# A change to a kernel

A Trainium2 kernel in raw Bass. Each change is traced through the code before it is run; then its result is given, and at the end why.

## The inputs

From the reference program:

~~~python
D_MODEL = 1024
BATCH = 1
SEQ = 256
DEPTH = 2
HEAD_DIM = 64
GROUP_HEADS = 4
GROUP_WIDTH = GROUP_HEADS * HEAD_DIM
N_GROUPS = 4
MIX_WIDTH = N_GROUPS * GROUP_WIDTH
ROPE_THETA = 10000.0
EPS = 1e-6
Q_BLOCK = 128
NEG = -1e30
MLA_Q_RANK = 192
MLA_KV_RANK = 128
MLA_NOPE = 64
MLA_ROPE = 32
MLA_V = 64
MLA_QK = MLA_NOPE + MLA_ROPE
SWA_KV_HEADS = 2
WINDOW = 128
MOBA_BLOCK = 256
MOBA_TOPK = 3
D_FF = 2816
CONV_WIDTH = 3
PLE_DIM = 256
SB_COLS = 3 * GROUP_WIDTH
MLA_COLS = MLA_Q_RANK + MLA_KV_RANK + MLA_ROPE
SWA_COLS = GROUP_WIDTH + 2 * SWA_KV_HEADS * HEAD_DIM
MOBA_COLS = 3 * GROUP_WIDTH
OFF_SB = 0
OFF_MLA = OFF_SB + SB_COLS
OFF_SWA = OFF_MLA + MLA_COLS
OFF_MOBA = OFF_SWA + SWA_COLS
N_IN = OFF_MOBA + MOBA_COLS
kernel_name = 'hybrid_parallel_head_groups_block'
_drawn_inputs = setup_inputs
def setup_inputs(seed: int = 0) -> dict:
    key = jax.random.key(seed)
    ks = jax.random.split(key, 32)
    f32 = jnp.float32
    def nrm(k, shape, fan_in):
        return jax.random.normal(k, shape, f32) * (fan_in ** -0.5)
    def gain(k, shape):
        return 1.0 + 0.05 * jax.random.normal(k, shape, f32)
    L = DEPTH
    return {
        'x': jax.random.normal(ks[0], (BATCH, SEQ, D_MODEL), f32),
        'p': jax.random.normal(ks[1], (DEPTH, BATCH, SEQ, PLE_DIM), f32),
        'positions': jnp.tile(jnp.arange(SEQ, dtype=jnp.int32)[None, :], (BATCH, 1)),
        'attn_norm': gain(ks[2], (L, D_MODEL)),
        'w_in': nrm(ks[3], (L, D_MODEL, N_IN), D_MODEL),
        'mla_q_norm': gain(ks[4], (L, MLA_Q_RANK)),
        'mla_w_uq': nrm(ks[5], (L, MLA_Q_RANK, GROUP_HEADS * MLA_QK), MLA_Q_RANK),
        'mla_kv_norm': gain(ks[6], (L, MLA_KV_RANK)),
        'mla_w_ukv': nrm(ks[7], (L, MLA_KV_RANK, GROUP_HEADS * (MLA_NOPE + MLA_V)), MLA_KV_RANK),
        'mla_q_gain': gain(ks[8], (L, MLA_QK)),
        'mla_k_gain': gain(ks[9], (L, MLA_QK)),
        'swa_q_gain': gain(ks[10], (L, HEAD_DIM)),
        'swa_k_gain': gain(ks[11], (L, HEAD_DIM)),
        'swa_sinks': 0.5 * jax.random.normal(ks[12], (L, GROUP_HEADS), f32),
        'moba_q_gain': gain(ks[13], (L, HEAD_DIM)),
        'moba_k_gain': gain(ks[14], (L, HEAD_DIM)),
        'group_norm': gain(ks[15], (L, MIX_WIDTH)),
        'w_o': nrm(ks[16], (L, MIX_WIDTH, D_MODEL), MIX_WIDTH * 2 * DEPTH),
        'ffn_norm': gain(ks[17], (L, D_MODEL)),
        'w_up': nrm(ks[18], (L, D_MODEL, 2 * D_FF), D_MODEL),
        'conv_w': nrm(ks[19], (L, CONV_WIDTH, 2 * D_FF), CONV_WIDTH),
        'conv_b': 0.01 * jax.random.normal(ks[20], (L, 2 * D_FF), f32),
        'w_down': nrm(ks[21], (L, D_FF, D_MODEL), D_FF * 2 * DEPTH),
        'ple_proj': nrm(ks[22], (L, PLE_DIM, D_MODEL), PLE_DIM * 2 * DEPTH),
        'ple_gate': nrm(ks[23], (L, D_MODEL, D_MODEL), D_MODEL),
    }
def setup_inputs(seed=0):
    import zlib
    import numpy as np
    out = dict(_drawn_inputs(seed))
    spreads = {}
    factors = {'mla_q_norm': 4.667,
     'mla_q_gain': 4.278,
     'mla_k_gain': 4.526,
     'swa_q_gain': 4.066,
     'swa_k_gain': 4.485,
     'swa_sinks': 64.0,
     'moba_q_gain': 4.8,
     'moba_k_gain': 4.567,
     'conv_b': 8.0}
    for name, (base, spread) in spreads.items():
        noise = np.random.default_rng([zlib.crc32(name.encode()), seed]).standard_normal(out[name].shape)
        drawn = base * np.exp(spread * noise) if base else spread * noise
        out[name] = __import__('jax').numpy.asarray(drawn.astype(out[name].dtype))
    for name, factor in factors.items():
        out[name] = (out[name] * factor).astype(out[name].dtype)
    return out
~~~

## The kernel

This version passes the check below. Parts that the changes do not touch are left out, as marked.

~~~python
from contextlib import ExitStack
import numpy as np
import concourse.bass as bass
from concourse import mybir
F32 = mybir.dt.float32
F32R = mybir.dt.float32r
BF16 = mybir.dt.bfloat16
I32 = mybir.dt.int32
ALU = mybir.AluOpType
ACT = mybir.ActivationFunctionType
AX = mybir.AxisListType
P = 128
D = 1024
SEQ = 256
DEPTH = 2
TT = SEQ // P
KT = D // P
H = 4
HD = 64
GW = H * HD
# ... lines 21 to 23 left out
QR, KVR = 192, 128
NOPE, PE_DIM = 64, 32
QK = NOPE + PE_DIM
# ... lines 27 to 40 left out
S_ALL = S_SINK + H
RING = 3
DEEP = 6
# ... lines 44 to 49 left out
WO_ROWS = [(0, 2), (2, 2), (6, 1), (7, 1), (4, 2)]
GATE_ROWS = [(0, 2), (2, 2), (4, 2), (6, 1), (7, 1)]
U_WO = len(WIN_PARTS)
U_PROJ = U_WO + len(WO_ROWS)
# ... lines 54 to 64 left out
U_AFTER = U_LOOP + 6 * LOOPS
U_GATE = U_AFTER + 2
# ... lines 67 to 70 left out
SLOT = 2048
COLS = ([n * w for _, w, _, n in WIN_PARTS] + [n * D for _, n in WO_ROWS]
# ... lines 73 to 84 left out
RS_MLA, RS_MOBA, RS_SWA = _cols(8), _cols(8), _cols(8)
# ... lines 86 to 88 left out
DENS = [_cols(8) for _ in range(3)]
# ... lines 90 to 93 left out
PER_LAYER = {
    "x_squared": 8, "roots": 12, "hn_ready": 8, "xT_ready": 12, "hT_act": 2, "hT_dve": 2,
# ... lines 96 to 103 stand in the diff
    "wo_done": 3, "x_mid": 4, "tap2": 4 * STEPS, "tap1": 4 * STEPS, "conv_done": 4 * STEPS,
    "silu": STEPS, "prod": STEPS, "g_high": STEPS, "g_low": STEPS, "p_T": 1, "pT_ready": 1,
    "proj_done": 3, "pp_ready": 4, "down_done": 3, "x_mlp": 4, "gate_ready": 3, "sigmoid": 4, "ple_term": 4,
    "x_done": 4, "tables": 1, "sg_landed": 16, "uq_landed": 16, "uq2_landed": 16,
    "ukv_landed": 16, "conv_landed": 16, "p_landed": 16, "ng_landed": 16, "gain_landed": 16,
# ... lines 109 to 114 stand in the diff
AT_START, AT_MIDDLE, AT_GATE = (4, 5, 6, 7), (5, 6, 4, 7), (0, 1, 2, 3)
PROJ_BANKS = (5, 6, 7, 4)
def part_heads(order, part):
    if part == 1:
        return slice(0, H)
    heads = order[part:part + 2]
    return slice(H + heads[0], H + heads[1] + 1, heads[1] - heads[0])
def build(nc, x_in, p_in, positions, w_in, w_uq, w_ukv, norm_gains, small_gains, w_o, w_up,
          conv_rows, w_down, ple_proj, ple_gate, out):
    with ExitStack() as ctx:
        def sb(name, shape, dt=F32):
            return ctx.enter_context(nc.sbuf_tensor(name, shape, dt))
# ... lines 127 to 130 left out
        wl = sb("wl", [P, DEEP, SLOT], F32R)
        wh = sb("wh", [P, RING, SLOT], F32R)
        x = sb("x", [P, TT, D])
        hn = sb("hn", [P, TT, D])
        hT = sb("hT", [P, KT, SEQ])
        hT_h = sb("hT_h", [P, KT, SEQ], F32R)
        hT_l = sb("hT_l", [P, KT, SEQ], F32R)
# ... lines 138 to 141 left out
        sg = sb("sg", [P, S_ALL])
        uq = sb("uq", [P, 2, H * QK])
        ukv = sb("ukv", [P, H * 2 * HD])
# ... lines 145 to 149 left out
        above = sb("above", [P, P], BF16)
# ... lines 151 to 153 left out
        pos_i = sb("pos_i", [P, TT], I32)
        pos_f = sb("pos_f", [P, TT])
        rope_c = sb("rope_c", [P, TT, HD])
        rope_s = sb("rope_s", [P, TT, HD])
# ... lines 158 to 163 left out
        lat = sb("lat", [P, 1536])
# ... lines 165 to 173 stand in the diff
        pb = sb("pb", [P, 1536])
        pt = sb("pt", [P, 1536])
        st = sb("st", [P, ST_ALL])
# ... lines 177 to 183 stand in the diff
        mkv = pr[:, 0].rearrange("p t (h n) -> p t h n", h=H)
# ... lines 185 to 195 left out
        pos_landed = sem("pos_landed")
        out_landed = sem("out_landed")
        consts_made = sem("consts_made")
        rope_step, rope_arg, rope_sin = sem("rope_step"), sem("rope_arg"), sem("rope_sin")
        rope_done = sem("rope_done")
# ... lines 201 to 206 stand in the diff
            t, half = divmod(i, 2)
            return t, slice(half * 512, (half + 1) * 512)
# ... lines 209 to 212 left out
        def unit_done(eng, layer, u, turn=0):
            eng.wait_ge(w_used, turn * 6 + (layer * UNITS + u + 1 + RING))
# ... lines 215 to 222 left out
        def _(sp):
            for t in range(TT):
                sp.dma_start(x[:, t, :], x_in[0, t * P:(t + 1) * P, :]).then_inc(x_landed[t], 16)
            for layer in range(DEPTH):
                base = before(layer)
                def load(src, u, turn=0):
                    slot, k = u % DEEP, src.shape[1]
                    if layer or u >= DEEP:
                        sp.wait_ge(w_used, turn * 6 + (layer * UNITS + u - DEEP + 1 + RING))
                    sp.dma_start(raw[:, slot, 0:COLS[u]].rearrange("p (k n) -> p k n", k=k),
                                 src).then_inc(raw_landed[slot], 16)
                def rows(w, k, n):
# ... lines 235 to 238 left out
                def load_down(s, u, turn=0):
                    load(w_down[layer][bass.ds(s * 256, 256), :].rearrange(
# ... lines 241 to 246 stand in the diff
                for s in range(LOOP_FROM):
# ... lines 248 to 261 left out
            for i in range(4):
                t, c = quarter(i)
                sp.wait_ge(F["x_done"], 4 * (DEPTH - 1) + i + 1)
                sp.dma_start(out[0, t * P:(t + 1) * P, c], x[:, t, c]).then_inc(out_landed, 16)
            sp.wait_ge(out_landed, 16 * 4)
        @block.gpsimd
        def _(pool):
            for t, v in ((neg_half, -0.5), (ident, 0.0), (causal, 0.0), (above, 0.0),
                         (neg_tri, -1.0), (neg_ones, -1.0)):
                pool.memset(t[:], v).then_inc(consts_made, 1)
# ... lines 272 to 274 left out
            last.then_inc(consts_made, 1)
            pool.wait_ge(consts_made, 7)
            for t, op, fill, sign in ((ident, ALU.not_equal, 1.0, 1), (causal, ALU.is_ge, NEG, 1),
                                      (above, ALU.is_gt, NEG, -1), (neg_tri, ALU.is_ge, 0.0, 1)):
                pool.affine_select(out=t[:], in_=t[:], compare_op=op, fill=fill, base=0,
                                   pattern=[[-sign, P]], channel_multiplier=sign
# ... lines 281 to 286 stand in the diff
                ins.then_inc(pool_step, 1)
# ... lines 288 to 293 left out
            for layer in range(DEPTH):
                base = before(layer)
                def low(u, turn=0):
                    slot, n = u % DEEP, COLS[u]
                    pool.wait_ge(h_made, turn * 6 + highs(layer, u))
                    pool.tensor_tensor(wl[:, slot, 0:n], raw[:, slot, 0:n],
                                       wh[:, u % RING, 0:n].bitcast(F32), ALU.subtract
                                       ).then_inc(ffn_l_made, 1)
                def x_root(n, t):
                    pool.wait_ge(F["x_squared"], base["x_squared"] + 4 * n + 2 * t + 2)
# ... lines 304 to 363 left out
                for u in range(U_AFTER, UNITS):
                    low(u)
                if layer + 1 < DEPTH:
                    pool.wait_ge(F["sg_landed"], 16 * (layer + 2))
# ... lines 368 to 386 stand in the diff
                                      accum_out=stat(ST_X + i))
# ... lines 388 to 393 stand in the diff
                    slot, n = u % DEEP, COLS[u]
                    act.wait_ge(raw_landed[slot],
# ... lines 396 to 411 left out
                def copied(dst, src, ready, n, done, **kw):
                    if ready == "unit":
                        unit_done(act, layer, n)
# ... lines 415 to 426 stand in the diff
                        w = (w.stop - w.start) // len(cols)
                        for i, col in enumerate(cols):
                            c = PART_COLS[part].start + i * w
                            act.activation(pb[:, c:c + w],
                                           ps[:, PART_BANKS[part], i * w:(i + 1) * w], ACT.Exp,
                                           bias=stat(NB + col), scale=stat(rs + col),
                                           accum_out=stat(den + col)
                                           ).then_inc(F["probs_ready"], 1)
# ... lines 435 to 443 left out
                def group_mix(n):
                    g = GROUP_ORDER[n]
                    copied(hT_h[:, 2 * g:2 * g + 2, :],
                           ps[:, 7, :].rearrange("p (k n) -> p k n", k=2),
                           "groups_T", n + 1, "mix_ready")
# ... lines 449 to 453 left out
                x_high(0, AT_START)
# ... lines 455 to 465 stand in the diff
                for t in range(TT):
                    act.wait_ge(F["pr_ready"], base["pr_ready"] + t + 1)
# ... lines 468 to 482 stand in the diff
                              ).then_inc(F["ng_landed"], 16)
                if layer + 1 < DEPTH:
                    act.wait_ge(F["hn_ready"], base["hn_ready"] + 4)
                    act.dma_start(ng[:, 0:D], norm_gains[layer + 1, 0:D].partition_broadcast(P)
                                  ).then_inc(F["gain_landed"], 16)
# ... lines 488 to 544 left out
                               ).then_inc(F["squared"], 1)
# ... lines 546 to 553 stand in the diff
                group_mix(0)
                for t in range(TT):
# ... lines 556 to 574 stand in the diff
                def pp_out(n):
                    copied(pp[n], ps[:, PROJ_BANKS[n], :], *(
# ... lines 577 to 579 left out
                for i in range(2):
                    act.wait_ge(F["x_mid"], base["x_mid"] + i + 1)
                    x_square(i).then_inc(F["x_squared"], 1)
                high(U_FFN + 1)
                for i in range(2, 4):
                    act.wait_ge(F["x_mid"], base["x_mid"] + i + 1)
                    x_square(i).then_inc(F["x_squared"], 1)
                pp_out(2)
# ... lines 588 to 594 stand in the diff
                    high(u + 1, turn)
                    if not (isinstance(s, int) and s < 2):
                        act.wait_ge(F["g_low"], base["g_low"] + s - 1)
                    for half in range(2):
                        unit_done(act, layer, this + half, turn)
                        for j in range(2):
                            f = bass.ds(s * 2 + (half * FT + j), 1)
                            act.activation(cv[par][:, 2 * half + j, :],
                                           ps[:, bank + half, j * 256:(j + 1) * 256],
                                           ACT.Identity, bias=conv[:, 3, f],
                                           scale=conv[:, 2, f]).then_inc(F["tap2"], 1)
# ... lines 606 to 626 left out
                for b in range(4):
                    t, c = quarter(b)
                    if b < 3:
                        act.wait_ge(F["gate_ready"], base["gate_ready"] + b + 1)
                    else:
# ... lines 632 to 641 stand in the diff
            pe.wait_ge(consts_made, 12)
            for layer in range(DEPTH):
                base = before(layer)
                def unit(u, turn=0):
                    if u in WHOLE:
                        pe.wait_ge(raw_landed[u % DEEP],
                                   (layer * (UNITS // DEEP) + u // DEEP + 1) * 16)
                    elif u < U_FFN:
                        pe.wait_ge(l_made, lows(layer, u))
                    else:
                        pe.wait_ge(ffn_l_made, turn * 6 + ffn_lows(layer, u))
                    return u % DEEP, u % RING
                def split_product(dst, a_h, a_l, b_h, b_l, start, stop):
                    pe.matmul(dst, a_h, b_h, start=start, stop=False, skip_group_check=True)
# ... lines 656 to 667 stand in the diff
                            mm = pe.matmul(o, hT[:, k, tok], raw[:, slot, c], start=k == 0,
                                           stop=k == KT - 1, skip_group_check=True)
                        else:
                            mm = split_product(o, hT_h[:, k, tok], hT_l[:, k, tok],
                                               wh[:, high, c], wl[:, slot, c], k == 0,
                                               k == KT - 1)
                    if t == TT - 1:
                        mm.then_inc(w_used, 1)
# ... lines 676 to 678 left out
                def project_T(u, bank):
                    slot, high = unit(u)
# ... lines 681 to 714 left out
                def scores(g, q, k, prev_mask, order=PAIRED):
                    def tile_0(heads):
                        for h in heads:
                            o = ps[:, 4, h * P:(h + 1) * P]
                            pe.matmul(o, q(h)[:, 0:P], k(h)[:, 0:P], start=(h == 0), stop=False,
                                      skip_group_check=True)
                            mm = pe.matmul(o, ident_b[:], causal[:], start=False, stop=True,
                                           skip_group_check=True)
                        return mm
                    def tile_1(heads, bank):
                        for i, h in enumerate(heads):
                            o = ps[:, bank, i * 256:(i + 1) * 256]
                            pe.matmul(o, q(h)[:, P:SEQ], k(h)[:, 0:SEQ], start=(i == 0),
                                      stop=False, skip_group_check=True)
                            if prev_mask is not None:
                                pe.matmul(o[:, 0:P], ident_b[:], prev_mask[:], start=False,
                                          stop=True, skip_group_check=True)
# ... lines 732 to 740 stand in the diff
                    for part, used in enumerate((2, 6, 8)):
# ... lines 742 to 747 left out
                def pv(g, v, bank, order=PAIRED):
                    for part in range(PARTS):
                        pe.wait_ge(F["pt_ready"], base["pt_ready"] + PARTS * g + part + 1)
# ... lines 751 to 756 left out
                        for i, h in enumerate(order[part:part + 2]):
                            for k in range(TT):
                                c = PART_COLS[part].start + i * 256 + k * P
                                mm = pe.matmul(ps[:, bank, 256 + h * HD:256 + (h + 1) * HD],
# ... lines 761 to 772 stand in the diff
                pe.wait_ge(F["xT_low"], base["xT_low"] + 4)
                project_T(M_SB_Q, 2)
# ... lines 775 to 784 left out
                for t in range(TT):
                    pe.wait_ge(F["lat_done"], base["lat_done"] + t + 1)
                    for n, (c, w) in enumerate(((0, P), (P, QR - P), (QR, KVR))):
                        mm = pe.transpose(ps[0:w, 4 + t, n * P:(n + 1) * P], pr[:, 0, t, c:c + w],
# ... lines 789 to 794 stand in the diff
# ... lines 795 to 797 left out
                for t in range(TT):
# ... lines 799 to 831 stand in the diff
                    for a, src in ((0, mq), (1, mk)):
# ... lines 833 to 912 left out
                for t in range(TT):
# ... lines 914 to 916 left out
                    mm.then_inc(F["moba_T"], 1)
# ... lines 918 to 921 left out
# ... lines 922 to 929 stand in the diff
                    for j in range(3):
                        mm = pe.transpose(ps[:, 2 + t, j * P:(j + 1) * P],
# ... lines 932 to 947 stand in the diff
# ... lines 948 to 953 left out
                def project_p(n):
                    slot, _ = unit(U_PROJ)
# ... lines 956 to 1006 left out
                for n, (k, m) in enumerate(GATE_ROWS):
# ... lines 1008 to 1029 stand in the diff
            rope_steps = [0]
# ... lines 1031 to 1039 left out
            def rope_angles():
                dve.wait_ge(pos_landed, 16)
                rope_chained(dve.tensor_copy(pos_f[:], pos_i[:]))
                dve.wait_ge(consts_made, 7)
                angle, turns = tmp[:, 128:192], tmp[:, 192:256]
                for t in range(TT):
                    rope_chained(ts(angle[:, t * 32:(t + 1) * 32], inv_freq[:], pos_f[:, t:t + 1],
                                    None, ALU.mult))
                rope_chained(ts(turns, angle, float(1.0 / (2.0 * np.pi)), MAGIC, ALU.mult,
                                ALU.add))
                rope_chained(ts(turns, turns, -MAGIC, None, ALU.add))
                for part in TWO_PI:
                    rope_chained(stt(angle, turns, -part, angle, ALU.mult, ALU.add))
                pi = 3.1415925
                rope_chained(ts(tmp[:, 0:64], angle, pi, -pi, ALU.min, ALU.max))
                rope_chained(ts(tmp[:, 64:128], tmp[:, 0:64], -1.0, None, ALU.mult))
                rope_chained(tt(tmp[:, 64:128], tmp[:, 64:128], tmp[:, 0:64], ALU.min))
                ts(tmp[:, 64:128], tmp[:, 64:128], float(np.pi / 2), None, ALU.add
                   ).then_inc(rope_arg, 1)
            def rope_tables():
                dve.wait_ge(rope_sin, 2)
                dve.tensor_copy(rope_c[:, :, 32:64], rope_c[:, :, 0:32])
                chained(ts(rope_s[:, :, 0:32], rope_s[:, :, 32:64], -1.0, None, ALU.mult))
                for a in range(2):
                    dve.tensor_copy(rope_c32[:, :, a * 16:(a + 1) * 16], rope_c[:, :, 0:32:2])
                    last = dve.tensor_copy(rope_s32[:, :, a * 16:(a + 1) * 16],
                                           rope_s[:, :, a * 32:(a + 1) * 32:2])
                last.then_inc(rope_done, 1)
# ... lines 1068 to 1082 stand in the diff
                        tt(hT_l[o], ps[:, banks[k], :].rearrange("p (k n) -> p k n", k=4),
                           hT_h[o].bitcast(F32), ALU.subtract).then_inc(F["xT_low"], 1)
# ... lines 1085 to 1108 left out
                def low(u):
                    slot, n = u % DEEP, COLS[u]
                    dve.wait_ge(h_made, highs(layer, u))
                    tt(wl[:, slot, 0:n], raw[:, slot, 0:n], wh[:, u % RING, 0:n].bitcast(F32),
                       ALU.subtract).then_inc(l_made, 1)
# ... lines 1114 to 1134 left out
                def row_max(g, rs, order=PAIRED, sinks=None):
                    if g:
                        dve.wait_ge(F["probs_ready"], base["probs_ready"] + 8 * g)
                    for part in range(PARTS):
# ... lines 1139 to 1156 left out
                        tt(col(SNK), sink, col(MX), ALU.subtract).then_inc(F["sink_arg"], 1)
                def probs_out(g):
                    group_low(g)
                    dve.wait_ge(F["pv_ready"], base["pv_ready"] + g + 1)
                    for part in range(PARTS):
                        dve.wait_ge(F["probs_T"], base["probs_T"] + PARTS * g + part + 1)
# ... lines 1163 to 1169 left out
                def divided(n, bank, den, pv_n):
                    dve.wait_ge(F["pv_ready"], base["pv_ready"] + pv_n)
                    chained(dve.reciprocal(stat(RDEN, 8), stat(den, 8)))
                    tt(out_heads(n), ps[:, bank, :].rearrange("p (t h n) -> p t h n", t=TT, h=H),
                       stat(RDEN, 8).rearrange("p (t h) -> p t h", t=TT).unsqueeze(3)
                       .broadcast_to([P, TT, H, HD]), ALU.mult).then_inc(F["group_out"], 1)
                def group_norm(n):
                    dve.wait_ge(F["roots"], base["roots"] + 7 + n)
                    c = GROUP_ORDER[n] * GW
                    for t in range(TT):
                        last = stt(hn[:, t, c:c + GW], hn[:, t, c:c + GW],
# ... lines 1181 to 1197 stand in the diff
                for a, c, w in ((ST_L, 0, QR), (ST_L + 2, QR, KVR), (ST_PE, QR + KVR, PE_DIM)):
                    last = dve.tensor_reduce(stat(a, 2), rot[:, :, c:c + w], AX.X, ALU.add)
                sums_made(last, 1)
                def rope32(o, src, scratch, shape):
                    full, half = [*shape, PE_DIM], [*shape, 16]
                    def table(a, c, w):
# ... lines 1204 to 1284 left out
                dve.wait_ge(F["moba_T"], base["moba_T"] + 2)
# ... lines 1286 to 1295 left out
                divided(2, 7, DENS[1], 3)
# ... lines 1297 to 1308 stand in the diff
                    for b in range(4):
# ... lines 1310 to 1312 left out
                        else:
# ... lines 1314 to 1320 stand in the diff
                    for tap, name, before in ((1, "tap1", "tap2"), (0, "conv_done", "tap1")):
                        d = 2 - tap
                        for i in range(4):
# ... lines 1324 to 1326 left out
                            dve.wait_ge(F[before], base[before] + s * 4 + (2 * half + 2 if tap else i + 1))
# ... lines 1328 to 1343 left out
                for b in range(4):
                    t, c = quarter(b)
                    dve.wait_ge(F["sigmoid"], base["sigmoid"] + b + 1)
                    tt(hn[:, t, c], pp[b], hn[:, t, c], ALU.mult
# ... lines 1348 to 1353 stand in the diff
    import concourse.bacc as bacc
# ... lines 1355 to 1362 left out
    conv_rows = np.concatenate([taps, bias], axis=2)
# ... lines 1364 to 1376 left out
~~~

## The check

Each version is built for the chip and then run in the instruction-level simulator with its race detector on. The run must end, and the outputs must be finite and agree with the reference within bounds. A version can fail by a data race, a semaphore race, a deadlock, NaN or inf, wrong values, a read of memory that it has not written, or a refusal by the build. The simulator fills memory that was never written with NaN and refuses most reads of bytes that still belong to an earlier tile. The race detector takes semaphore waits and drains, with what follows from them, as order. Queue order serves between TensorE's matmuls and transposes, except in the row-tile case below; on another engine it does not order a compute instruction's write after an earlier compute instruction's read, whatever the distance. It also counts as data races, when nothing orders them, two engines on one PSUM bank and 32-partition quadrant, reads included; two matmuls from different row tiles of one tiling mode into one bank and quadrant; and two Pool instructions in which different Q7 cores both read or both write the same 16 partitions, the cores being counted from each operand's start partition. A wait on an engine's compute instruction covers its earlier compute instructions. Most reads of SBUF or PSUM bytes last written under another tensor's name are refused, padding included.

## Change 1, to the kernel above

~~~diff
--- before.py
+++ after.py
@@ -96,8 +96,8 @@
     "xT_high": 12, "xT_low": 12, "pr_ready": 6, "squared": 7, "sums_ready": 4, "ssk_ready": 1,
     "lat_done": 2, "lat_T": 2, "cT_ready": 2, "mla_up": 2, "mla_up_ready": 4, "v_ready": 6,
     "mla_qk": 2, "mla_T": 2, "mT_ready": 4, "conv_T": 1, "conv_ready": 1, "moba_qk": 1,
-    "moba_T": 2, "mobaT_ready": 2, "swa_qk": 1, "swa_T": 2, "swaT_ready": 2, "sbT_ready": 2,
-    "scores_ready": 9, "half_scores": 3, "half_z": 1, "softmax_bias": 9, "sink_arg": 3,
+    "moba_T": 2, "mobaT_ready": 6, "swa_qk": 1, "swa_T": 2, "swaT_ready": 6, "sbT_ready": 3,
+    "scores_ready": 9, "softmax_bias": 9, "sink_arg": 3,
     "sink_exp": 1, "probs_ready": 24, "probs_T": 9, "pt_ready": 9, "pv_ready": 4,
     "group_out": 4, "group_sq": 8, "group_done": 4, "sb_z": 3, "sb_abs": 3, "sb_exp": 3,
     "sb_log": 3, "sb_soft": 3, "sb_minus": 3, "sb_probs": 3, "groups_T": 4, "mix_ready": 4, "mix_low": 4,
@@ -109,6 +109,8 @@
 }
 PAIRED = (0, 2, 1, 3)
 GROUPED = (0, 1, 2, 3)
+EVEN_ODD = ((slice(0, HD), slice(0, H, 2)), (slice(HD, P), slice(1, H, 2)))
+LOW_HIGH = ((slice(0, HD), slice(0, 2)), (slice(HD, P), slice(2, H)))
 PART_BANKS = (5, 4, 6)
 PART_COLS = (slice(512, 1024), slice(0, 512), slice(1024, 1536))
 PARTS = 3
@@ -165,9 +167,9 @@
         kpe = sb("kpe", [P, TT, PE_DIM])
         tmp = sb("tmp", [P, 1024])
         mT = sb("mT", [P, 2, H, SEQ])
-        qkT_moba = sb("qkT_moba", [P, 4, SEQ])
-        qkT_swa = sb("qkT_swa", [P, 3, SEQ])
-        qkT_sb = sb("qkT_sb", [P, 4, SEQ])
+        qk_moba = sb("qk_moba", [P, H + 2, SEQ])
+        qk_swa = sb("qk_swa", [P, H + 1, SEQ])
+        qk_sb = sb("qk_sb", [P, H + 2, SEQ])
         v_moba = sb("v_moba", [P, TT, GW])
         v_swa = sb("v_swa", [P, TT, 2 * HD])
         v_sb = sb("v_sb", [P, TT, GW])
@@ -177,7 +179,7 @@
         conv_raw = sb("conv_raw", [2 * FT, 4, P])
         neg_half = sb("neg_half", [P, 16])
         ps = ctx.enter_context(nc.psum_tensor("ps", [P, 8, 512], F32))
-        mk = qkT_moba[:].rearrange("p k n -> p (k n)")[:, 0:TT * H * QK].rearrange(
+        mk = hT[:].rearrange("p k n -> p (k n)")[:, 0:TT * H * QK].rearrange(
             "p (t h n) -> p t h n", t=TT, h=H)
         mq = lat[:, 0:768].rearrange("p (t h n) -> p t h n", t=TT, h=H)
         cT = lat[:, 768:1536].rearrange("p (k n) -> p k n", k=3)
@@ -201,6 +203,14 @@
         dve_step, pool_step = sem("dve_step"), sem("pool_step")
         F = {name: sem(name) for name in PER_LAYER}
         block = ctx.enter_context(nc.Block())
+        def load_small(eng, layer):
+            eng.dma_start(sg[:], small_gains[layer].partition_broadcast(P)
+                          ).then_inc(F["sg_landed"], 16)
+            eng.dma_start(uq[:, 0, :], w_uq[layer][0:P, :]).then_inc(F["uq_landed"], 16)
+            eng.dma_start(uq[0:QR - P, 1, :], w_uq[layer][P:QR, :]
+                          ).then_inc(F["uq2_landed"], 16)
+            eng.dma_start(ukv[:], w_ukv[layer]).then_inc(F["ukv_landed"], 16)
+            eng.dma_start(conv_raw[:], conv_rows[layer]).then_inc(F["conv_landed"], 16)
         def before(layer):
             return {name: layer * count for name, count in PER_LAYER.items()}
         def quarter(i):
@@ -241,6 +251,8 @@
                         "(k p) n -> p k n", p=P), u, turn)
                 for u, (c, w, k, n) in enumerate(WIN_PARTS):
                     load(rows(w_in, k, n)[:, :, c:c + w], u)
+                    if layer == 0 and u == M_MLA_B:
+                        load_small(sp, 0)
                 for n, (k, m) in enumerate(WO_ROWS):
                     load(rows(w_o, k, m), U_WO + n)
                 load(rows(ple_proj, 0, 2), U_PROJ)
@@ -281,6 +293,11 @@
                                    ).then_inc(consts_made, 1)
             pool.wait_ge(consts_made, 8)
             pool.tensor_copy(ident_b[:], ident[:]).then_inc(consts_made, 1)
+            pool.wait_ge(consts_made, 12)
+            pool.memset(uq[QR - P:P, 1, :], 0.0).then_inc(consts_made, 1)
+            pool.wait_ge(consts_made, 13)
+            for t in (qk_sb, qk_moba, qk_swa):
+                pool.memset(t[:, 0:H, :], 0.0).then_inc(consts_made, 1)
             steps = [0]
             def chained(ins):
                 steps[0] += 1
@@ -368,19 +385,10 @@
                     make_tables()
         @block.scalar
         def _(act):
+            act.dma_start(pos_i[:], positions.rearrange("a (t p) -> p (a t)", p=P),
+                          allow_slow_non_contiguous=True).then_inc(pos_landed, 16)
             act.dma_start(ng[:, 0:D], norm_gains[0, 0:D].partition_broadcast(P)
                           ).then_inc(F["gain_landed"], 16)
-            act.dma_start(pos_i[:], positions.rearrange("a (t p) -> p (a t)", p=P),
-                          allow_slow_non_contiguous=True).then_inc(pos_landed, 16)
-            def load_small(layer):
-                act.dma_start(sg[:], small_gains[layer].partition_broadcast(P)
-                              ).then_inc(F["sg_landed"], 16)
-                act.dma_start(uq[:, 0, :], w_uq[layer][0:P, :]).then_inc(F["uq_landed"], 16)
-                act.dma_start(uq[0:QR - P, 1, :], w_uq[layer][P:QR, :]
-                              ).then_inc(F["uq2_landed"], 16)
-                act.dma_start(ukv[:], w_ukv[layer]).then_inc(F["ukv_landed"], 16)
-                act.dma_start(conv_raw[:], conv_rows[layer]).then_inc(F["conv_landed"], 16)
-            load_small(0)
             def x_square(i):
                 t, c = quarter(i)
                 return act.activation(hn[:, t, c], x[:, t, c], ACT.Square,
@@ -388,6 +396,10 @@
             for i in range(4):
                 act.wait_ge(x_landed[i // 2], 16)
                 x_square(i).then_inc(F["x_squared"], 1)
+            act.wait_ge(rope_arg, 1)
+            for table, a in ((rope_s[:, :, 32:64], 0), (rope_c[:, :, 0:32], 64)):
+                act.activation(table, tmp[:, a:a + 64].rearrange("p (t n) -> p t n", t=TT),
+                               ACT.Sin).then_inc(rope_sin, 1)
             for layer in range(DEPTH):
                 base = before(layer)
                 def high(u, turn=0):
@@ -415,12 +427,12 @@
                     else:
                         act.wait_ge(F[ready], base[ready] + n)
                     act.activation(dst, src, ACT.Copy, **kw).then_inc(F[done], 1)
-                def exps(g, rs, den, order=PAIRED):
+                def exps(g, rs, den, order=PAIRED, parts=range(PARTS)):
                     if g:
                         act.wait_ge(F["probs_T"], base["probs_T"] + PARTS * g)
                     else:
                         act.wait_ge(F["pv_ready"], base["pv_ready"] + 1)
-                    for part in range(PARTS):
+                    for part in parts:
                         act.wait_ge(F["softmax_bias"], base["softmax_bias"] + PARTS * g + part + 1)
                         cols = range(ST_ALL)[part_heads(order, part)]
                         w = PART_COLS[part]
@@ -455,11 +467,6 @@
                 high(2)
                 act.dma_start(p_sb[:], p_in[layer, 0].rearrange("(t p) n -> p t n", p=P)
                               ).then_inc(F["p_landed"], 16)
-                if layer == 0:
-                    act.wait_ge(rope_arg, 1)
-                    for table, a in ((rope_s[:, :, 32:64], 0), (rope_c[:, :, 0:32], 64)):
-                        act.activation(table, tmp[:, a:a + 64].rearrange("p (t n) -> p t n", t=TT),
-                                       ACT.Sin).then_inc(rope_sin, 1)
                 for t in range(TT):
                     copied(pr[:, 0, t, 0:MLA_COLS], ps[:, t, 0:MLA_COLS], "unit", M_MLA_B,
                            "pr_ready")
@@ -468,15 +475,19 @@
                     act.activation(rot[:, t, 0:MLA_COLS], pr[:, 0, t, 0:MLA_COLS], ACT.Square
                                    ).then_inc(F["squared"], 1)
                 high(3)
-                copied(qkT_sb[:, 0:2, :], ps[:, 2, :].rearrange("p (k n) -> p k n", k=2),
-                       "unit", M_SB_Q, "sbT_ready", scale=HD ** -0.5)
+                if layer == 0:
+                    act.wait_ge(consts_made, 16)
+                for rows, heads in EVEN_ODD:
+                    copied(qk_sb[rows, heads, :],
+                           ps[rows, 2, :].rearrange("p (k n) -> p k n", k=2),
+                           "unit", M_SB_Q, "sbT_ready", scale=HD ** -0.5)
                 copied(pT[:], ps[:, 6, :].rearrange("p (k n) -> p k n", k=2), "p_T", 1, "pT_ready")
                 high(4)
                 for t in range(TT):
                     copied(cT[:, :, t * P:(t + 1) * P],
                            ps[:, 4 + t, 0:384].rearrange("p (k n) -> p k n", k=3),
                            "lat_T", 1 + t, "cT_ready")
-                copied(qkT_sb[:, 2:4, :], ps[:, 3, :].rearrange("p (k n) -> p k n", k=2),
+                copied(qk_sb[:, H:H + 2, :], ps[:, 3, :].rearrange("p (k n) -> p k n", k=2),
                        "unit", M_SB_K, "sbT_ready")
                 high(5)
                 act.dma_start(ng[:, D:3 * D], norm_gains[layer, D:3 * D].partition_broadcast(P)
@@ -546,8 +557,12 @@
                 group_squares(0)
                 high(11)
                 for t in range(TT):
-                    copied(qkT_moba[:, :, t * P:(t + 1) * P],
-                           ps[:, t, :].rearrange("p (k n) -> p k n", k=4),
+                    for rows, heads in EVEN_ODD:
+                        copied(qk_moba[rows, heads, t * P:(t + 1) * P],
+                               ps[rows, t, 0:256].rearrange("p (k n) -> p k n", k=2),
+                               "moba_T", 1 + t, "mobaT_ready")
+                    copied(qk_moba[:, H:H + 2, t * P:(t + 1) * P],
+                           ps[:, t, 256:512].rearrange("p (k n) -> p k n", k=2),
                            "moba_T", 1 + t, "mobaT_ready")
                 exps(0, RS_MLA, DENS[0])
                 unit_done(act, layer, M_MOBA_V)
@@ -556,19 +571,23 @@
                     copied(v_moba[:, t, :], ps[:, 2 + t, 0:256], "unit", M_MOBA_V, "v_ready")
                 high(12)
                 group_squares(1)
-                for t in range(TT):
-                    copied(qkT_swa[:, :, t * P:(t + 1) * P],
-                           ps[:, 2 + t, 0:384].rearrange("p (k n) -> p k n", k=3),
+                exps(1, RS_MOBA, DENS[1], parts=(0, 1))
+                for t in range(TT):
+                    for rows, heads in LOW_HIGH:
+                        copied(qk_swa[rows, heads, t * P:(t + 1) * P],
+                               ps[rows, 2 + t, 0:256].rearrange("p (k n) -> p k n", k=2),
+                               "swa_T", 1 + t, "swaT_ready")
+                    copied(qk_swa[:, H, t * P:(t + 1) * P], ps[:, 2 + t, 256:384],
                            "swa_T", 1 + t, "swaT_ready")
-                exps(1, RS_MOBA, DENS[1])
+                exps(1, RS_MOBA, DENS[1], parts=(2,))
                 group_mix(1)
                 high(13)
                 group_squares(2)
                 exps(2, RS_SWA, DENS[2], GROUPED)
                 act.wait_ge(F["sink_arg"], base["sink_arg"] + PARTS)
                 act.activation(stat(SNK, 8), stat(SNK, 8), ACT.Exp).then_inc(F["sink_exp"], 1)
+                group_mix(2)
                 high(14)
-                group_mix(2)
                 group_squares(3)
                 group_mix(3)
                 high(U_FFN)
@@ -588,7 +607,7 @@
                 pp_out(3)
                 x_high(4, AT_MIDDLE)
                 if layer + 1 < DEPTH:
-                    load_small(layer + 1)
+                    load_small(act, layer + 1)
                 def mlp(s, par, this, u, turn=0):
                     bank = 4 + 2 * par
                     high(u, turn)
@@ -632,10 +651,10 @@
                         unit_done(act, layer, UNITS - 1)
                     act.activation(hn[:, t, c], ps[:, b, :], ACT.Sigmoid
                                    ).then_inc(F["sigmoid"], 1)
-                if layer + 1 < DEPTH:
-                    for i in range(4):
-                        act.wait_ge(F["x_done"], base["x_done"] + i + 1)
-                        x_square(i).then_inc(F["x_squared"], 1)
+                    if layer + 1 < DEPTH and b % 2:
+                        for i in (b - 1, b):
+                            act.wait_ge(F["x_done"], base["x_done"] + i + 1)
+                            x_square(i).then_inc(F["x_squared"], 1)
         @block.tensor
         def _(pe):
             pe.sem_inc(w_used, RING)
@@ -656,12 +675,12 @@
                     pe.matmul(dst, a_h, b_l, start=False, stop=False, skip_group_check=True)
                     return pe.matmul(dst, a_l, b_h, start=False, stop=stop,
                                      skip_group_check=True)
-                def project_tile(u, t, banks, col, quarters=None):
+                def project_tile(u, t, banks, col, quarters=None, part=None):
                     (slot, high), (_, w, k0, n) = unit(u), WIN_PARTS[u]
                     if quarters is not None:
                         name = ("hT_act", "hT_dve")[t]
                         pe.wait_ge(F[name], base[name] + quarters + 1)
-                    for i in range(n):
+                    for i in part or range(n):
                         k, c, tok = k0 + i, slice(i * w, (i + 1) * w), slice(t * P, (t + 1) * P)
                         o = ps[:, banks[t], col:col + w]
                         if u in WHOLE:
@@ -732,9 +751,8 @@
                             mm = pe.matmul(o[:, P:256], ident_b[:], causal[:], start=False,
                                            stop=True, skip_group_check=True)
                         return mm
-                    tile_0(order[0:2]).then_inc(F["half_scores"], 1)
+                    tile_0(order[0:2])
                     tile_1(order[0:2], 5).then_inc(F["scores_ready"], 1)
-                    pe.wait_ge(F["half_scores"], base["half_scores"] + g + 1)
                     tile_0(order[2:4]).then_inc(F["scores_ready"], 1)
                     tile_1(order[2:4], 6).then_inc(F["scores_ready"], 1)
                 def probs_T(g):
@@ -761,12 +779,11 @@
                                                pt[:, c:c + P], v(h, k), start=(k == 0),
                                                stop=(k == TT - 1), skip_group_check=True)
                     mm.then_inc(F["pv_ready"], 1)
-                def head(qkT, pair, h):
-                    return qkT[(h % 2) * HD:(h % 2) * HD + HD, pair + h // 2, :]
                 x_T(hn, AT_START, ("hn_ready", 0), quarters=(0, 1))
                 project_tile(M_MLA_A, 0, (0, 1), 0, quarters=0)
+                project_tile(M_MLA_B, 0, (0, 1), 0, quarters=1, part=(0, 1))
                 x_T(hn, AT_START, ("hn_ready", 0), quarters=(2, 3))
-                project_tile(M_MLA_B, 0, (0, 1), 0, quarters=1)
+                project_tile(M_MLA_B, 0, (0, 1), 0, part=(2, 3))
                 project_tile(M_MLA_A, 1, (0, 1), 0, quarters=0)
                 project_tile(M_MLA_B, 1, (0, 1), 0, quarters=1)
                 pe.wait_ge(F["conv_landed"], base["conv_landed"] + 16)
@@ -789,6 +806,8 @@
                                           ident[:])
                     mm.then_inc(F["lat_T"], 1)
                 project_T(M_SB_K, 3)
+                if layer == 0:
+                    pe.wait_ge(consts_made, 16)
                 pe.wait_ge(F["uq_landed"], base["uq_landed"] + 16)
                 pe.wait_ge(F["uq2_landed"], base["uq2_landed"] + 16)
                 pe.wait_ge(F["ukv_landed"], base["ukv_landed"] + 16)
@@ -799,33 +818,29 @@
                     tok = slice(t * P, (t + 1) * P)
                     o = ps[:, 4 + 2 * t, 0:H * QK]
                     pe.matmul(o, cT[:, 0, tok], uq[:, 0, :], start=True, stop=False)
-                    pe.matmul(o, cT[0:QR - P, 1, tok], uq[0:QR - P, 1, :], start=False, stop=True)
+                    pe.matmul(o, cT[:, 1, tok], uq[:, 1, :], start=False, stop=True)
                     pe.matmul(ps[:, 5 + 2 * t, :], cT[:, 2, tok], ukv[:], start=True, stop=True
                               ).then_inc(F["mla_up"], 1)
                 pe.wait_ge(F["pr_ready"], base["pr_ready"] + 2)
                 project(M_SB_V, (0, 1), 0)
-                pe.wait_ge(F["sbT_ready"], base["sbT_ready"] + 2)
+                pe.wait_ge(F["sbT_ready"], base["sbT_ready"] + 3)
                 project(M_MOBA_Q, (2, 3), 0)
                 pe.wait_ge(F["mla_up_ready"], base["mla_up_ready"] + 4)
                 for b in range(2):
                     for j in range(2):
                         h = PAIRED[2 * b + j]
                         o = ps[:, 4 + b, j * 256:(j + 1) * 256]
-                        pe.matmul(o, head(qkT_sb, 2, h)[:, 0:P], head(qkT_sb, 0, h),
+                        pe.matmul(o, qk_sb[:, H + h // 2, 0:P], qk_sb[:, h, :],
                                   start=(j == 0), stop=False, skip_group_check=True)
                         mm = pe.matmul(o[:, 0:P], ident_b[:], above[:], start=False, stop=True,
                                        skip_group_check=True)
                     mm.then_inc(F["sb_z"], 1)
                 for i, h in enumerate(PAIRED):
                     o = ps[:, 6, h * P:(h + 1) * P]
-                    if i == 2:
-                        pe.wait_ge(F["half_z"], base["half_z"] + 1)
-                    pe.matmul(o, head(qkT_sb, 2, h)[:, P:SEQ], head(qkT_sb, 0, h)[:, P:SEQ],
+                    pe.matmul(o, qk_sb[:, H + h // 2, P:SEQ], qk_sb[:, h, P:SEQ],
                               start=(i == 0), stop=False, skip_group_check=True)
                     mm = pe.matmul(o, ident_b[:], above[:], start=False, stop=True,
                                    skip_group_check=True)
-                    if i == 1:
-                        mm.then_inc(F["half_z"], 1)
                 mm.then_inc(F["sb_z"], 1)
                 project(M_MOBA_K, (2, 3), 256)
                 def mla_T(t):
@@ -922,8 +937,8 @@
                 probs_T(0)
                 pe.wait_ge(F["mix_low"], base["mix_low"] + 1)
                 pv(0, lambda h, k: mkv[:, k, h, NOPE:], 7)
-                pe.wait_ge(F["mobaT_ready"], base["mobaT_ready"] + 2)
-                scores(1, lambda h: head(qkT_moba, 0, h), lambda h: head(qkT_moba, 2, h), None)
+                pe.wait_ge(F["mobaT_ready"], base["mobaT_ready"] + 6)
+                scores(1, lambda h: qk_moba[:, h, :], lambda h: qk_moba[:, H + h // 2, :], None)
                 pe.wait_ge(F["v_ready"], base["v_ready"] + 6)
                 pe.wait_ge(F["swa_qk"], base["swa_qk"] + 1)
                 for t in range(TT):
@@ -932,16 +947,14 @@
                                           pr[:, 1, t, j * P:(j + 1) * P], ident[:])
                     mm.then_inc(F["swa_T"], 1)
                 project_out(0, (0, 1))
-                pe.wait_ge(F["swaT_ready"], base["swaT_ready"] + 2)
+                pe.wait_ge(F["swaT_ready"], base["swaT_ready"] + 6)
                 project_out(0, (2,))
                 group_T(1)
                 project_out(0, (3,))
                 probs_T(1)
                 pe.wait_ge(F["mix_low"], base["mix_low"] + 2)
                 pv(1, lambda h, k: v_moba[:, k, h * HD:(h + 1) * HD], 7)
-                scores(2, lambda h: qkT_swa[(h // 2) * HD:(h // 2) * HD + HD, h % 2, :],
-                       lambda h: qkT_swa[(h // 2) * HD:(h // 2) * HD + HD, 2, :], above,
-                       GROUPED)
+                scores(2, lambda h: qk_swa[:, h, :], lambda h: qk_swa[:, H, :], above, GROUPED)
                 project_out(1, (0, 1, 2))
                 group_T(2)
                 project_out(1, (3,))
@@ -1008,22 +1021,21 @@
                     if n < 2:
                         wide(U_GATE + n, m, k, hT_h, hT_l, n == 0, False,
                              split=8 if n == 0 else None)
-                for b in range(4):
-                    t, half = divmod(b, 2)
+                for t in range(TT):
                     tok = slice(t * P, (t + 1) * P)
-                    for n, (k0, m) in enumerate(GATE_ROWS):
-                        if n < 2:
-                            continue
-                        slot, high = unit(U_GATE + n)
-                        for k in range(m):
-                            c = slice(k * D + half * 512, k * D + half * 512 + 512)
-                            mm = split_product(ps[:, b, :], hT_h[:, k0 + k, tok],
-                                               hT_l[:, k0 + k, tok], wh[:, high, c],
-                                               wl[:, slot, c], False, k0 + k == KT - 1)
-                        if b == 3:
+                    for n in range(2, len(GATE_ROWS)):
+                        (k0, m), (slot, high) = GATE_ROWS[n], unit(U_GATE + n)
+                        for half in range(2):
+                            b = 2 * t + half
+                            for k in range(m):
+                                c = slice(k * D + half * 512, k * D + half * 512 + 512)
+                                mm = split_product(ps[:, b, :], hT_h[:, k0 + k, tok],
+                                                   hT_l[:, k0 + k, tok], wh[:, high, c],
+                                                   wl[:, slot, c], False, k0 + k == KT - 1)
+                            if n == len(GATE_ROWS) - 1 and b < 3:
+                                mm.then_inc(F["gate_ready"], 1)
+                        if t == TT - 1:
                             mm.then_inc(w_used, 1)
-                    if b < 3:
-                        mm.then_inc(F["gate_ready"], 1)
         @block.vector
         def _(dve):
             tt, stt, ts = dve.tensor_tensor, dve.scalar_tensor_tensor, dve.tensor_scalar
@@ -1068,15 +1080,15 @@
                 dve.wait_ge(rope_done, 1)
             for layer in range(DEPTH):
                 base = before(layer)
-                def norm(n):
-                    for i in range(4):
+                def norm(n, quarters, base):
+                    for i in quarters:
                         t, c = quarter(i)
                         dve.wait_ge(F["roots"], base["roots"] + 10 * n + t + 1)
                         g = ng[:, n * D + c.start:n * D + c.stop]
                         stt(hn[:, t, c], x[:, t, c], stat(ST_X + 6 + t), g, ALU.mult, ALU.mult
                             ).then_inc(F["hn_ready"], 1)
-                def x_low(n, banks):
-                    for k in range(4):
+                def x_low(n, banks, quarters=range(4)):
+                    for k in quarters:
                         t, half = divmod(k, 2)
                         o = (slice(None), slice(4 * half, 4 * half + 4), slice(t * P, (t + 1) * P))
                         dve.wait_ge(F["xT_high"], base["xT_high"] + n + k + 1)
@@ -1181,17 +1193,19 @@
                                    stat(ST_G + 4 * n + 2 + t),
                                    ng[:, G_GROUP + c:G_GROUP + c + GW], ALU.mult, ALU.mult)
                     last.then_inc(F["group_done"], 1)
-                dve.wait_ge(F["gain_landed"], base["gain_landed"] + 16)
-                norm(0)
+                if layer == 0:
+                    rope_angles()
+                    dve.wait_ge(F["gain_landed"], 16)
+                    norm(0, range(4), base)
+                x_low(0, AT_START, (0, 1))
                 for half in range(2):
                     dve.wait_ge(F["xT_ready"], base["xT_ready"] + 2 + half + 1)
                     dve.tensor_copy(hT[:, 4 * half:4 * half + 4, P:SEQ],
                                     ps[:, AT_START[2 + half], :].rearrange("p (k n) -> p k n", k=4)
                                     ).then_inc(F["hT_dve"], 1)
-                x_low(0, AT_START)
+                x_low(0, AT_START, (2, 3))
                 low(2)
                 if layer == 0:
-                    rope_angles()
                     rope_tables()
                 dve.wait_ge(F["sg_landed"], base["sg_landed"] + 16)
                 dve.wait_ge(F["squared"], base["squared"] + 2)
@@ -1297,12 +1311,12 @@
                 row_max(2, RS_SWA, GROUPED, S_SINK)
                 low(13)
                 group_norm(2)
-                low(14)
                 probs_out(2)
                 dve.wait_ge(F["probs_ready"], base["probs_ready"] + 24)
                 dve.wait_ge(F["sink_exp"], base["sink_exp"] + 1)
                 chained(tt(stat(DENS[2], 8), stat(DENS[2], 8), stat(SNK, 8), ALU.add))
                 divided(3, 7, DENS[2], 4)
+                low(14)
                 group_norm(3)
                 group_low(3)
                 def add_to_x(name, unit, done):
@@ -1314,7 +1328,7 @@
                             unit_done(dve, layer, unit)
                         tt(x[:, t, c], x[:, t, c], ps[:, b, :], ALU.add).then_inc(F[done], 1)
                 add_to_x("wo_done", U_PROJ - 1, "x_mid")
-                norm(1)
+                norm(1, range(4), base)
                 x_low(4, AT_MIDDLE)
                 def mlp(s, par):
                     bank = 4 + 2 * par
@@ -1348,6 +1362,10 @@
                        ).then_inc(F["ple_term"], 1)
                     dve.wait_ge(F["ple_term"], base["ple_term"] + b + 1)
                     tt(x[:, t, c], x[:, t, c], hn[:, t, c], ALU.add).then_inc(F["x_done"], 1)
+                    if layer + 1 < DEPTH and b > 1:
+                        if b == 2:
+                            dve.wait_ge(F["gain_landed"], 16 * (layer + 2))
+                        norm(0, ((0, 1), (2, 3))[b - 2], before(layer + 1))
 def kernel(x, p, positions, attn_norm, w_in, mla_q_norm, mla_w_uq, mla_kv_norm, mla_w_ukv,
            mla_q_gain, mla_k_gain, swa_q_gain, swa_k_gain, swa_sinks, moba_q_gain, moba_k_gain,
            group_norm, w_o, ffn_norm, w_up, conv_w, conv_b, w_down, ple_proj, ple_gate):
~~~

### Trace

1. Hunks in order.
- PER_LAYER: `mobaT_ready` 2→6, `swaT_ready` 2→6, `sbT_ready` 2→3; `half_scores` and `half_z` dropped.
- EVEN_ODD and LOW_HIGH added.
- qkT_* (4, 3, 4 blocks) become qk_* (6, 5, 6); `mk` moves onto hT columns 0:768.
- `load_small(eng, layer)` is shared; SP issues it for layer 0.
- Pool zeroes uq[64:128,1] and the q blocks; `consts_made` goes to 16.
- ACT: pos_i DMA first, Sin before the layers, `exps` with parts, masked q copies, group_mix(2) before high(14), squares inside the sigmoid loop.
- PE: `part` in project_tile, half waits removed, full 128-row operands for uq and the scores, gate loop reordered.
- DVE: rope_angles first, next layer's norm(0) at b=2 and 3, x_low split round the hT copies, low(14) later.

2. `consts_made`: 6 memsets + `last` = 7, four affine_selects = 11, ident_b = 12. Pool waits 12, the uq memset gives 13, Pool waits 13, three memsets give 16. The uq memset starts at partition 64, so its Q7 cores differ from those of full-height instructions. The waits at 12 and 13 order both sides, and the last three memsets share one core mapping.

3. Are the q blocks right? SB q was `[(h%2)*64..., h//2]`. EVEN_ODD puts rows 0:64 into heads 0,2 and rows 64:128 into heads 1,3, from k = h//2. The opposite half stays zero, and k is `qk_sb[:, H + h//2]`, so the 128-row product adds zero times finite k. MoBA is the same. SWA was row half h//2, block h%2; LOW_HIGH puts rows 0:64 into heads 0,1 and rows 64:128 into 2,3, with k in block H. In layer 0, ACT waits `consts_made` 16 before its first q copy and PE waits 16 too. Layer 1 writes only the same halves, so the zeros survive.

4. Counts: SB 2 q + 1 k = 3. MoBA (2+1)·2 = 6. SWA (2+1)·2 = 6. The PE waits are base+3, +6, +6, and they protect banks 2,3 (SB), 0,1 (MoBA) and 2,3 (SWA) before project or project_out rewrites them.

5. uq: `cT[:, 1, tok]` now reads partitions 64:128. Their source is `ps[:, 4 + t, 0:384]`, whose transpose wrote only 64 rows in columns 128:256. Is it NaN there? x_T at AT_START filled banks 4 and 5 on all partitions, and ACT already copied them in full. uq rows 64:128 are zero, both loads write only 0:64, so finite times zero adds nothing.

6. Removed `half_scores` and `half_z`: they separated rows 0:64 from rows 64:128 in banks 4 and 6. Every SB, MoBA and SWA matmul there now starts at partition 0 with 128 rows, so no two row tiles meet. In bank 4 `start=(h == 0)` falls on the first of PAIRED and of GROUPED; later heads find clear bits in their own columns, as the Trainium skill's PSUM page describes for one `first_mm` per bank. DVE still waits on `scores_ready` by part.

7. `mk` on hT: hT is read by the WHOLE matmuls of M_MLA_A/B. DVE reaches mk only after `squared`, which follows ACT's pr copies behind unit_done(M_MLA_B), which cover both token tiles. Layer 1's hT writes follow `xT_ready`, incremented by PE after its mk transposes. The tensor name is the same, hT. Whether a left-out alias uses hT meanwhile is not printed.

8. Start of layer 0. DVE rope_angles needs pos_landed and consts_made 7. ACT issues the pos DMA first, does four squares, then waits `rope_arg`; DVE needs nothing later from ACT before it. Pool's roots need only the squares. `rope_tables` waits `rope_sin` 2 before anything printed reuses tmp. SP's small loads sit after unit 1, where no wait blocks; later increments of those semaphores come in mid-layer, after their first values were used.

9. project_tile: A covers k 0..3, so B has 4 pieces, k 4..7. Parts (0,1) and (2,3) cover them once; `hT_act` +2 is waited before the first. x_T between them writes banks 6,7, not bank 0. Tile 0 increments nothing.

10. DVE now waits `xT_high` 1,2 before its hT copies of banks 6,7. ACT must make those for banks 4,5. PE's x_T(2,3) needs hn_ready and hT_act, not hT_dve. Could ACT's x_high wait for `hT_dve` before k=0? The body of x_high is left out. A wait placed at k=2 closes without a cycle; nothing printed shows one earlier.

11. `exps(1, parts=(0,1))` needs probs_T 3 and softmax_bias 4,5, then the SWA copies, then part 2. PE issues swa_T before waiting swaT_ready, and probs_T(1) after it. `scores_ready` for group 1 precedes both. probs_ready still adds 2+4+2 = 8 in order.

12. ACT group_mix(2) before high(14): groups_T 3 comes from PE after project_out(1,(0,1,2)), which uses an earlier W_o unit. group_norm(2) on DVE follows low(13), and high(13) is earlier on ACT. Unit 14 holds rows (4,2), the SWA group, whose output exists only after divided(3); so low(14) after it should starve nobody.

13. Gate: t=0 runs units n=2,3,4 over banks 0,1, then t=1 over banks 2,3. All three stay live in RING 3, as needed. Gate_ready rises at b=0,1,2 on n=4, k=7; w_used rises three times in t=1, in unit order. ACT's b=3 waits the last unit. One matmul never carries both increments.

14. Early norm. ACT at b=1 waits x_done 1,2 and squares into hn quarters 0,1; DVE's reads of them are behind x_done. Pool's root t=0 follows x_squared +2. DVE at b=2 has issued x_done 3, waits gain_landed 32 and roots 13, and writes hn quarters 0,1, while ACT's sigmoid touches 2,3. At b=3: x_done 4, squares 3,4, root 14, norm of 2,3. No cycle. The x reads are ordered through x_done, x_squared and roots. `before` is rebound only inside mlp, so `before(layer + 1)` resolves to the function.

15. Earlier hn_ready lets PE start layer 1's x_T in banks 4 and 5 while ACT still does the sigmoid on bank 3. PE writes bank 0 only after `hT_act`, which ACT issues after all sigmoids. hT_h is rewritten after xT_ready, which PE raises behind the gate matmuls.

16. Space grows by 6 blocks × 1 KiB = 6 KiB per partition. The total cannot be formed, as many allocations are left out.

17. Weighing: no printed fault stands. The riskiest new access is DVE's early write of hn for layer 1, closed by `dve.wait_ge(F["roots"], base["roots"] + 10 * n + t + 1)`. What remains is the unseen x_high wait, unseen aliases of hT, and space. The forecast is that the run ends with correct values.

Verdict before the run: it passes the check (chance of passing: 80 in 100).

### Result

The version passed the check. It also gave the right result on a Trainium2 chip.

## Why change 1 passed

A near version failed with a data race:

~~~text
RaceCondition: Serialization hazard (Pool instruction with Q7 core 4 writing SBUF partitions 64-79 then Pool instruction with Q7 core 0 writing SBUF partitions 64-79): the earlier instruction is Pool instruction #48 and engine Pool is only synchronized with Pool instructions through #44 when the current instruction issues; two Q7 cores both reading, or both writing, the same 16 SBUF partitions at the same time can corrupt data and hang the Pool engine (seen on trn2 hardware). Make the Pool engine wait for the earlier instruction's completion before it issues the current one.
Earlier instruction:
[cut]
~~~

From that version to this one:

~~~diff
--- before.py
+++ after.py
@@ -294,5 +294,7 @@
             pool.wait_ge(consts_made, 8)
             pool.tensor_copy(ident_b[:], ident[:]).then_inc(consts_made, 1)
+            pool.wait_ge(consts_made, 12)
             pool.memset(uq[QR - P:P, 1, :], 0.0).then_inc(consts_made, 1)
+            pool.wait_ge(consts_made, 13)
             for t in (qk_sb, qk_moba, qk_swa):
                 pool.memset(t[:, 0:H, :], 0.0).then_inc(consts_made, 1)
~~~

The most fragile addition is `pool.memset(uq[QR - P:P, 1, :], 0.0)`. Its operand starts at partition 64, so Q7 core 0 serves partitions 64-79. In the full-height Pool instructions before it, core 4 serves them. The Trainium skill's GPSIMD page says consecutive Pool instructions are no barrier between cores; the message adds that two cores both writing the same 16 partitions is a hazard.

The count closes it. Six memsets and `last` give 7, four `affine_select`s give 11, and the `ident_b` copy gives 12. `pool.wait_ge(consts_made, 12)` therefore holds the memset until all of them have completed.

The near version lacks that line. Its last printed wait is `consts_made` 8, which cannot cover all four selects and the copy. The message fits: core 4, then core 0, on 64-79, the earlier instruction #48, with Pool synchronized only through #44. The pair is likely a late full-height constant instruction, such as the `ident_b` copy, and the `uq` memset; the cut message does not name them.

`pool.wait_ge(consts_made, 13)` guards the reverse order, core 0 and then core 4 in the `qk_*` memsets. Its absence alone was not run.

The trace in hindsight. The forecast was right. Step 2 decided it: it counted to 12, 13 and 16, saw that a start at partition 64 changes the cores, and placed both waits. The left-out `x_high` body (step 10), possible aliases of `hT` (step 7) and the space total (step 16) stayed open; the pass settles them as far as the build and the check go, and the chip result was right too. Step 8's "after unit 1", step 9's "A covers k 0..3" and step 12's "Unit 14 holds rows (4,2)" rested on left-out values of `M_MLA_B`, `WIN_PARTS` and `U_WO`.

To carry over. When a Pool instruction is added whose operand starts at a partition other than 0, map its Q7 cores from that start and count the semaphore waits against its full-height Pool neighbours, both before and after it.
